# A change to a kernel

A Trainium2 kernel in Tile. Each change is traced through the code before it is run; then its result is given, and at the end why.

## The inputs

From the reference program:

~~~python
D_MODEL = 2048
BATCH = 1
SEQ = 256
DEPTH = 2
HEAD_DIM = 128
N_RET_HEADS = D_MODEL // (2 * HEAD_DIM)
N_NA_HEADS = D_MODEL // (2 * HEAD_DIM)
N_DIFF_HEADS = D_MODEL // (2 * HEAD_DIM)
N_X_HEADS = 4
X_HEAD_DIM = 128
N_MEM = 256
GRID_W = 64
NA_WIN_ROWS = 8
NA_WIN_COLS = 16
RET_CHUNK = 128
ATTN_BLOCK = 128
FFN_HIDDEN = -((-8 * D_MODEL) // (3 * 256)) * 256
RMS_EPS = 1e-6
kernel_name = "hybrid_retention_na_diffattn_encoder"
~~~

The reference program's inputs, by name, type and shape:

~~~text
x: float32 [1, 256, 2048]
mem: float32 [1, 256, 2048]
norm_mix_g: float32 [2, 2048]
norm_xattn_g: float32 [2, 2048]
norm_mem_g: float32 [2, 2048]
norm_ffn_g: float32 [2, 2048]
w_in_ab: float32 [1, 2048, 7168]
ret_decay_fwd: float32 [1, 8]
ret_decay_bwd: float32 [1, 8]
ret_out_g: float32 [1, 128]
na_q_g: float32 [1, 128]
na_k_g: float32 [1, 128]
na_rpb: float32 [1, 8, 15, 31]
w_out_ab: float32 [1, 2048, 2048]
w_in_c: float32 [1, 2048, 6144]
diff_q_g: float32 [1, 128]
diff_k_g: float32 [1, 128]
lambda_q1: float32 [1, 128]
lambda_k1: float32 [1, 128]
lambda_q2: float32 [1, 128]
lambda_k2: float32 [1, 128]
diff_out_g: float32 [1, 256]
w_out_c: float32 [1, 2048, 2048]
w_xq: float32 [2, 2048, 512]
w_xkv: float32 [2, 2048, 1024]
w_xo: float32 [2, 512, 2048]
xq_g: float32 [2, 128]
xk_g: float32 [2, 128]
w_ffn_in: float32 [2, 2048, 11264]
w_ffn_out: float32 [2, 5632, 2048]
~~~

## The kernel

This version passes the check below.

~~~python
import math
from collections import deque
from contextlib import ExitStack
import concourse.bass as bass
import concourse.tile as tile
from concourse import mybir
from concourse._compat import with_exitstack
from concourse.masks import make_identity
F32 = mybir.dt.float32
F32R = mybir.dt.float32r
AF = mybir.ActivationFunctionType
ALU = mybir.AluOpType
AX = mybir.AxisListType
P = 128
D = 2048
T = 256
HD = 128
NB = 512
HID = 5632
EPS = 1e-6
SCALE = HD ** -0.5
LAM_INIT = 0.8 - 0.6 * math.exp(-0.3 * 1)
NEG = -1e30
LAND, MOVE = 2, 5
FFN_GROUPS = ((0, 4), (4, 8), (8, 11))
OPENING = {2: (2, 3), 4: (-1,), 6: (4, 5), 8: (-2,), 10: (6, 7), 12: (-3,), 14: (-4,)}
class Side:
    CAP = 5
    def __init__(self):
        self.tasks = []
        self.now = 0
        self.units = 0
    def add(self, gen, wait=0, cond=None):
        task = {"gen": gen, "at": self.now + wait, "cond": cond, "done": False, "on": False}
        self.tasks.append(task)
        return task
    def _step(self, task):
        task["on"] = True
        try:
            w = next(task["gen"])
            d, task["cond"] = w if isinstance(w, tuple) else (w, None)
            task["at"] = self.now + d
        except StopIteration:
            task["done"] = True
            self.tasks.remove(task)
    def _ready(self, task):
        started = task["on"] or sum(t["on"] for t in self.tasks) < self.CAP
        return started and (task["cond"] is None or task["cond"]())
    def pump(self, n=1):
        self.now += 1
        self.units += 1
        for _ in range(n):
            for task in self.tasks:
                if task["at"] <= self.now and self._ready(task):
                    self._step(task)
                    break
    def drain(self, targets):
        for target in list(targets):
            while not target["done"]:
                ready = [t for t in self.tasks[:self.tasks.index(target) + 1] if self._ready(t)]
                best = min(ready, key=lambda t: t["at"])
                self.now = max(self.now, best["at"])
                self._step(best)
@with_exitstack
def trunk_kernel(
    ctx: ExitStack,
    tc: tile.TileContext,
    x, mem, x_t, mem_t, gains,
    w_in_ab, dec_f, dec_b, rpb_rows, w_out_ab,
    w_in_c, lq1, lk1, lq2, lk2, w_out_c,
    w_xq, w_xkv, w_xo, w_ffn_in, w_ffn_out,
    out,
):
    nc = tc.nc
    def pool(name, bufs, **kw):
        return ctx.enter_context(tc.tile_pool(name=name, bufs=bufs, **kw))
    const = pool("const", 1)
    big = pool("big", 1)
    rawp = pool("rawp", 3)
    hip = pool("hip", 3)
    lop = pool("lop", 3)
    qk = pool("qk", 1)
    vp = pool("vp", 2)
    pp = pool("pp", 2)
    zp = pool("zp", 4)
    sqp = pool("sqp", 1)
    m8 = pool("m8", 1)
    att = pool("att", 7)
    sm = pool("sm", 4)
    dram = pool("dram", 4, space=bass.MemoryType.DRAM)
    ps_acc = pool("ps_acc", 2, space=bass.MemoryType.PSUM)
    ps_t = pool("ps_t", 2, space=bass.MemoryType.PSUM)
    ps_a = pool("ps_a", 2, space=bass.MemoryType.PSUM)
    x_sb = const.tile([P, 2, D], F32, name="x_sb")
    x_v = x[0].rearrange("(t p) d -> p t d", p=P)
    def load_x(b):
        nc.sync.dma_start(x_sb[:, :, b * NB:(b + 1) * NB], x_v[:, :, b * NB:(b + 1) * NB])
    gcol = const.tile([P, P + 11], F32, name="gcol")
    nc.scalar.dma_start(gcol, gains)
    xts = {}
    def load_xt(u):
        xts[u] = att.tile([P, 2, T], F32, tag="att", name="xt")
        nc.sync.dma_start(xts[u], x_t[:, 2 * u:2 * u + 2])
    load_xt(0)
    ident = const.tile([P, P], F32, name="ident")
    make_identity(nc, ident)
    mhalf = const.tile([P, 16], F32, name="mhalf")
    nc.gpsimd.memset(mhalf, -0.5)
    warm = const.tile([P, 1], F32, name="warm")
    nc.scalar.activation(warm, mhalf[:, 0:1], AF.Exp)
    tdiff = const.tile([P, 2, T], F32, name="tdiff")
    nc.gpsimd.iota(tdiff, pattern=[[-P, 2], [1, T]], base=0, channel_multiplier=-1,
                   allow_small_or_imprecise_dtypes=True)
    tabs = tdiff
    wmask = const.tile([P, 64], F32, name="wmask")
    nc.gpsimd.memset(wmask, 0.0)
    for q in range(2):
        lo_v, hi_v = wmask[64 * q:64 * q + 64, 0:48], wmask[64 * q:64 * q + 64, 16:64]
        nc.gpsimd.affine_select(lo_v, lo_v, pattern=[[1, 48]], compare_op=ALU.is_ge,
                                fill=NEG, base=8, channel_multiplier=-1)
        nc.gpsimd.affine_select(hi_v, hi_v, pattern=[[-1, 48]], compare_op=ALU.is_ge,
                                fill=NEG, base=7 - 16, channel_multiplier=1)
    lg = const.tile([P, 16], F32, name="lg")
    nlg = const.tile([P, 16], F32, name="nlg")
    lam = const.tile([P, 1], F32, name="lam")
    c_ret, c_naq, c_nak, c_dq, c_dk, c_do, c_xq, c_xk = 0, 1, 2, 3, 4, 5, 7, 9
    hcol = gcol[:, P:]
    def gain(i, layer, k):
        c = i * 32 + layer * 16 + k
        return gcol[:, c:c + 1]
    def head_gain(c):
        return hcol[:, c:c + 1]
    def params():
        for c, n, f in ((c_naq, 1, SCALE), (c_dq, 1, SCALE), (c_xq, 2, SCALE), (c_do, 2, 1.0 - LAM_INIT)):
            nc.vector.tensor_scalar(hcol[:, c:c + n], hcol[:, c:c + n], f, None, op0=ALU.mult)
        return
        yield
    def decays():
        dec = sm.tile([P, 16], F32, name="dec")
        nc.scalar.dma_start(dec[:, 0:8], dec_f.broadcast_to([P, 8]))
        nc.scalar.dma_start(dec[:, 8:16], dec_b.broadcast_to([P, 8]))
        e_t = sm.tile([P, 16], F32, name="e_t")
        z_t = sm.tile([P, 16], F32, name="z_t")
        z2 = sm.tile([P, 16], F32, name="z2")
        pl = sm.tile([P, 16], F32, name="pl")
        nc.vector.scalar_tensor_tensor(out=e_t, in0=dec, scalar=-1.0, in1=dec, op0=ALU.mult, op1=ALU.min)
        nc.scalar.activation(e_t, e_t, AF.Exp)
        nc.vector.tensor_scalar(z_t, e_t, 2.0, None, op0=ALU.add)
        nc.vector.reciprocal(z_t, z_t)
        nc.vector.tensor_mul(z_t, z_t, e_t)
        nc.vector.tensor_mul(z2, z_t, z_t)
        nc.vector.tensor_scalar(pl, z2, 2.0 / 17.0, 2.0 / 15.0, op0=ALU.mult, op1=ALU.add)
        for n in (13, 11, 9, 7, 5, 3, 1):
            nc.vector.tensor_mul(pl, pl, z2)
            nc.vector.tensor_scalar(pl, pl, 2.0 / n, None, op0=ALU.add)
        nc.vector.tensor_mul(pl, pl, z_t)
        nc.vector.tensor_scalar(nlg, dec, -1.0, 0.0, op0=ALU.mult, op1=ALU.max)
        nc.vector.tensor_add(nlg, nlg, pl)
        nc.vector.tensor_scalar(lg, nlg, -1.0, None, op0=ALU.mult)
        return
        yield
    def lambdas():
        lrow = att.tile([P, 4, HD], F32, tag="att", name="lrow")
        for i, l in enumerate((lq1, lk1, lq2, lk2)):
            nc.scalar.dma_start(lrow[:, i, :], l.broadcast_to([P, HD]))
        lprod = att.tile([P, 2, HD], F32, tag="att", name="lprod")
        lsum = sm.tile([P, 2], F32, name="lsum")
        lr = lrow.rearrange("p (a b) d -> p a b d", b=2)
        nc.vector.tensor_tensor(lprod, lr[:, :, 0, :], lr[:, :, 1, :], op=ALU.mult)
        nc.vector.tensor_reduce(lsum, lprod, axis=AX.X, op=ALU.add)
        nc.scalar.activation(lsum, lsum, AF.Exp)
        nc.vector.scalar_tensor_tensor(out=lam, in0=lsum[:, 1:2], scalar=-1.0, in1=lsum[:, 0:1],
                                       op0=ALU.mult, op1=ALU.add)
        nc.vector.tensor_scalar(lam, lam, LAM_INIT, None, op0=ALU.add)
        return
        yield
    def pair(which, name):
        hi = big.tile([P, 16, T], F32R, tag=f"{which}h", name=f"{name}h")
        lo = big.tile([P, 16, T], F32R, tag=f"{which}l", name=f"{name}l")
        return hi, lo
    side = Side()
    K4 = (0, 512, 1024, 1536)
    KT4 = (0, 4, 8, 12)
    LOOK = 2
    def woven(nblocks, nu, early, lead=2):
        head = [(b, u) for b in range(lead) for u in range(early)]
        head += [(b, u) for b in range(lead) for u in range(early, nu)]
        return head + [(b, u) for b in range(lead, nblocks) for u in range(nu)]
    def by_rows(nblocks, lead):
        head = [(b, 2 * c + u) for c in range(4) for b in range(lead) for u in range(2)]
        return head + [(b, u) for b in range(lead, nblocks) for u in range(8)]
    plan = []
    def phase(w2, rows, cols, order=None):
        nu = 2 * len(rows)
        plan.append((w2, rows, cols, order or [(b, u) for b in range(len(cols)) for u in range(nu)]))
    four = tuple(b * NB for b in range(4))
    cols_ab = [c + gi * NB for gi in range(2) for c in (4096, 5120, 6144)]
    cols_ab += [c + gi * NB for gi in range(2) for c in (0, 1024, 2048)] + [3072, 3072 + NB]
    cols_c = [c + b * NB for b in range(4) for c in (0, 2048, 4096)]
    start = [(b, 2 * c + u) for c in range(4) for b in range(2) for u in range(2)]
    start += [(b, u) for b in range(2, len(cols_ab)) for u in range(8)]
    for layer in range(2):
        j = layer // 2
        if layer % 2 == 0:
            phase(w_in_ab[j], K4, cols_ab, start)
            phase(w_out_ab[j], (1024, 1536, 0, 512), four, woven(4, 8, 6))
        else:
            phase(w_in_c[j], K4, cols_c, woven(len(cols_c), 8, 6))
            phase(w_out_c[j], K4, four, woven(4, 8, 6))
        phase(w_xkv[layer], K4, (0,))
        phase(w_xq[layer], K4, (0,))
        phase(w_xkv[layer], K4, (NB,))
        phase(w_xo[layer], (0,), four, woven(4, 2, 1))
        for g0, g1 in FFN_GROUPS:
            n = 2 * (g1 - g0)
            cols = [c + b * NB for b in range(g0, g1) for c in (0, HID)]
            phase(w_ffn_in[layer], K4, cols, by_rows(n, 4) if g0 == 0 else None)
            phase(w_ffn_out[layer], tuple(b * NB for b in range(g0, g1)), four, woven(4, n, n - 2))
    units = [(i, b, u) for i, ph in enumerate(plan) for b, u in ph[3]]
    ahead = deque()
    raws = {}
    at = {"unit": 0, "phase": 0}
    def prepare():
        i, b, u = units[at["unit"]]
        w2, rows, cols, _ = plan[i]
        c, h = u // 2, u % 2
        if (i, b, c) not in raws:
            raw = raws[i, b, c] = rawp.tile([P, 4, NB], F32, name="raw")
            src = w2[rows[c]:rows[c] + 512, cols[b]:cols[b] + NB].rearrange("(k p) n -> p k n", p=P)
            if at["unit"] == 0:
                nc.sync.dma_start(raw[:, 0:2], src[:, 0:2])
                load_xt(1)
                nc.sync.dma_start(raw[:, 2:4], src[:, 2:4])
            else:
                nc.sync.dma_start(raw, src)
            for what in OPENING.get(at["unit"], ()):
                (load_xt if what >= 0 else load_x)(what if what >= 0 else -1 - what)
        raw = raws[i, b, c]
        if h:
            del raws[i, b, c]
        wh = hip.tile([P, 2, NB], F32R, name="wh")
        wl = lop.tile([P, 2, NB], F32R, name="wl")
        for j in ((0, 1), (1, 2)) if at["unit"] == 0 else ((0, 2),):
            js, rs = slice(*j), slice(2 * h + j[0], 2 * h + j[1])
            nc.scalar.copy(wh[:, js], raw[:, rs])
            nc.vector.tensor_sub(wl[:, js], raw[:, rs], wh[:, js])
        ahead.append((wh, wl))
        at["unit"] += 1
    def gemm(kts, src, epi, gate=None, steps=1, wide=False):
        hi, lo = src
        w2, rows, cols, order = plan[at["phase"]]
        at["phase"] += 1
        nu = 2 * len(rows)
        accs, left = {}, {}
        for b, u in order:
            side.drain((gate or {}).get(u, ()))
            if b not in accs:
                pools = ((ps_acc, f"acc{t}") for t in range(2))
                if wide and b in (2, 3):
                    pools = ((ps_t, "pt"), (ps_t, "pt")) if b == 2 else ((ps_a, "pa"), (ps_a, "pa"))
                accs[b] = [q.tile([P, NB], F32, tag=tag, name=f"acc{t}") for t, (q, tag) in enumerate(pools)]
                left[b] = nu
            while len(ahead) <= LOOK and at["unit"] < len(units):
                prepare()
            wh, wl = ahead.popleft()
            acc = accs[b]
            first, left[b] = left[b] == nu, left[b] - 1
            last = left[b] == 0
            for t in range(2):
                ts = slice(t * P, (t + 1) * P)
                for j in range(2):
                    kt = kts[u // 2] + 2 * (u % 2) + j
                    nc.tensor.matmul(acc[t], lhsT=hi[:, kt, ts], rhs=wh[:, j], start=first and j == 0, stop=False)
                    nc.tensor.matmul(acc[t], lhsT=hi[:, kt, ts], rhs=wl[:, j], start=False, stop=False)
                    nc.tensor.matmul(acc[t], lhsT=lo[:, kt, ts], rhs=wh[:, j], start=False, stop=last and j == 1)
            if last:
                epi(b, acc)
            side.pump(steps)
    def rsqrt_mean(dst, ss, n):
        w = dst.shape[-1] if len(dst.shape) == 2 else dst.shape[1] * dst.shape[2]
        nc.vector.tensor_scalar(dst, ss, 1.0 / n, EPS, op0=ALU.mult, op1=ALU.add)
        mh = mhalf[:, :w]
        if len(dst.shape) == 3:
            mh = mh.rearrange("p (a b) -> p a b", b=dst.shape[2])
        nc.gpsimd.tensor_tensor(dst, dst, mh, op=ALU.pow)
    def square_sum(dst, src):
        junk = sqp.tile([P, NB], F32, tag="sq", name="junk")
        nc.scalar.activation(junk, src, AF.Square, accum_out=dst)
    def turn(srcs, u):
        pt = ps_t.tile([P, 2, T], F32, tag="pt", name="pt")
        for j in range(2):
            for t in range(2):
                c = (2 * u + j) * P
                nc.tensor.transpose(pt[:, j, t * P:(t + 1) * P], srcs[t][:, c:c + P], ident)
        return pt
    def gained(dst, kt, src, g):
        hi, lo = dst[0][:, kt], dst[1][:, kt]
        nc.scalar.activation(hi, src, AF.Copy, scale=g)
        nc.vector.scalar_tensor_tensor(out=lo, in0=src, scalar=g, in1=hi.bitcast(F32),
                                       op0=ALU.mult, op1=ALU.subtract)
    def feed_turned(dst, u, src, gi, layer):
        for j in range(2):
            k = 2 * u + j
            gained(dst, k, src[:, j], gain(gi, layer, k))
    def feed_first(dst, u):
        feed_turned(dst, u, xts.pop(u), 0, 0)
        return
        yield
    def block_sums(srcs, b, ssr):
        for t in range(2):
            square_sum(ssr[0][:, t, b:b + 1], srcs[t])
        if b == 3:
            finish_rstd(ssr)
        return
        yield
    def finished(tasks):
        tasks = list(tasks)
        return lambda: all(t["done"] for t in tasks)
    def regroup(srcs, room=""):
        if room == "m8":
            both = m8.tile([P, 2, 4 * T], F32, tag="m8", name="zz")
            zt, zT = both[:, 0], both[:, 1]
        elif room:
            zt, zT = (qk.tile([P, 4 * T], F32, tag=room + x, name="zz") for x in "hl")
        else:
            zt, zT = (vp.tile([P, 4 * T], F32, tag="v" + x, name="zz") for x in "hl")
        zt = zt.rearrange("p (j k t b) -> p j k t b", j=4, k=4, t=2)
        for t in range(2):
            nc.vector.transpose(zt[:, :, :, t], srcs[t].rearrange("p (k j a) -> p j k a", j=4, a=32))
        zd = dram.tile([4, 32, 4, T], F32, name="zd")
        nc.sync.dma_start(zd.rearrange("i a j n -> (i a) (j n)"), zt.rearrange("p j k t b -> p (j k t b)"))
        yield LAND
        for j in range(4):
            nc.gpsimd.dma_start(zT[32 * j:32 * j + 32].rearrange("a (i n) -> a i n", i=4),
                                zd[:, :, j].rearrange("i a n -> a i n"))
        yield MOVE - LAND
        return zT.rearrange("p (i k t b) -> p i k t b", i=4, k=4, t=2)
    def feed_turns(dst, b, u, srcs, gi, layer, ssr):
        pt = turn(srcs, u)
        for j in range(2):
            k = 4 * b + 2 * u + j
            gained(dst, k, pt[:, j], gain(gi, layer, k))
        square_sum(ssr[0][:, u, b:b + 1], srcs[u])
        return
        yield
    def feed(dst, b, srcs, gi, layer, ssr, room):
        for t in range(2):
            square_sum(ssr[0][:, t, b:b + 1], srcs[t])
        if b == 3:
            finish_rstd(ssr)
        zT = yield from regroup(srcs, room)
        for k in range(4):
            g = gain(gi, layer, 4 * b + k)
            hi, lo = (x[:, 4 * b + k].rearrange("p (t i b) -> p t i b", t=2, i=4) for x in dst)
            src = zT[:, :, k].rearrange("p i t b -> p t i b")
            nc.scalar.activation(hi, src, AF.Copy, scale=g)
            for t in range(2):
                nc.vector.scalar_tensor_tensor(out=lo[:, t], in0=src[:, t], scalar=g, in1=hi[:, t].bitcast(F32),
                                               op0=ALU.mult, op1=ALU.subtract)
    def feed_x(dst, b, gi, layer, ssr, room=""):
        return [side.add(feed(dst, b, x_block(b), gi, layer, ssr, room))] * 2
    def split(hi, lo, src):
        nc.scalar.copy(hi, src)
        nc.vector.tensor_sub(lo, src, hi)
    def product(out, lhs, rhs, start, stop):
        (lh, ll), (rh, rl) = lhs, rhs
        nc.tensor.matmul(out, lhsT=lh, rhs=rh, start=start, stop=False)
        nc.tensor.matmul(out, lhsT=lh, rhs=rl, start=False, stop=False)
        nc.tensor.matmul(out, lhsT=ll, rhs=rh, start=False, stop=stop)
    def part(pair, *index):
        return tuple(x[(slice(None),) + index] for x in pair)
    def gained_pair(dst, src, g):
        hi, lo = dst
        nc.scalar.activation(hi, src, AF.Copy, scale=g)
        dims = "p a b -> p (a b)"
        nc.vector.scalar_tensor_tensor(
            out=lo.rearrange(dims), in0=src.rearrange(dims), scalar=g, in1=hi.bitcast(F32).rearrange(dims),
            op0=ALU.mult, op1=ALU.subtract)
    def evac(acc, rstd):
        zs = []
        for t in range(2):
            z = zp.tile([P, NB], F32, tag="z", name="z")
            nc.scalar.activation(z, acc[t], AF.Copy, scale=rstd[0][:, t:t + 1])
            zs.append(z)
        return zs
    def heads_T(zs, dst, g):
        for u in range(2):
            pt = turn(zs, u)
            gained_pair(part(dst, slice(2 * u, 2 * u + 2)), pt, g)
            if u == 0:
                yield 0
    def head_sums(srcs):
        ss = sm.tile([P, 2, 4], F32, name="ss")
        for t in range(2):
            sq = sqp.tile([P, NB], F32, tag="sq", name="sq")
            nc.scalar.activation(sq, srcs[t], AF.Square)
            nc.vector.tensor_reduce(ss[:, t, :], sq.rearrange("p (h d) -> p h d", d=HD), axis=AX.X, op=ALU.add)
        return ss
    def head_scale(dst, src, rr, t):
        nc.vector.tensor_tensor(dst.rearrange("p (h d) -> p h d", d=HD), src.rearrange("p (h d) -> p h d", d=HD),
                                rr[:, t, :].unsqueeze(2).broadcast_to([P, 4, HD]), op=ALU.mult)
    def turned(name):
        return tuple(qk.tile([P, 4, T], F32R, name=name + x) for x in "hl")
    def normed_T(acc, rstd, gc, name, wait=4):
        r1, r2 = rstd
        ss = head_sums(acc)
        rr = sm.tile([P, 2, 4], F32, name="rr")
        nc.vector.tensor_tensor(ss, ss, r2.unsqueeze(2).broadcast_to([P, 2, 4]), op=ALU.mult)
        rsqrt_mean(rr, ss, HD)
        nc.vector.tensor_tensor(rr, rr, r1.unsqueeze(2).broadcast_to([P, 2, 4]), op=ALU.mult)
        zs = []
        for t in range(2):
            z = zp.tile([P, NB], F32, tag="z", name="z")
            head_scale(z, acc[t], rr, t)
            zs.append(z)
        d = turned(name)
        return d, side.add(heads_T(zs, d, head_gain(gc)), wait)
    def plain_T(acc, rstd, name, mul):
        zs = evac(acc, rstd)
        d = turned(name)
        return d, side.add(heads_T(zs, d, mul), 3)
    def prepared(g):
        return lambda: all(n in g and g[n]["done"] for n in ("tq", "tk"))
    def tokens(acc, rstd):
        d = tuple(vp.tile([P, 2, NB], F32, name="v" + x).bitcast(F32R) for x in "hl")
        for t in range(2):
            hi, lo = part(d, t)
            r = rstd[0][:, t:t + 1]
            nc.scalar.activation(hi, acc[t], AF.Copy, scale=r)
            nc.vector.scalar_tensor_tensor(out=lo, in0=acc[t], scalar=r, in1=hi.bitcast(F32),
                                           op0=ALU.mult, op1=ALU.subtract)
        return d
    def plain_tokens(acc, rstd):
        d = vp.tile([P, 2, NB], F32, name="vh")
        for t in range(2):
            nc.scalar.activation(d[:, t], acc[t], AF.Copy, scale=rstd[0][:, t:t + 1])
        return d
    def scores(lhs, rhs, h):
        ps = ps_a.tile([P, 2, T], F32, tag="pa", name="pa_s")
        for t in range(2):
            product(ps[:, t], part(lhs, h, slice(t * P, (t + 1) * P)), part(rhs, h), True, True)
        return ps
    def att_pair(src):
        d = tuple(pp.tile([P, 2, T], F32R, name="p" + x) for x in "hl")
        split(*d, src)
        return d
    def softmax_exp(src, pr):
        mx = sm.tile([P, 2], F32, name="mx")
        se = sm.tile([P, 2], F32, name="se")
        rc = sm.tile([P, 2], F32, name="rc")
        nc.vector.tensor_reduce(mx, src, axis=AX.X, op=ALU.max, negate=True)
        for t in range(2):
            nc.scalar.activation(pr[:, t], src[:, t], AF.Exp, bias=mx[:, t:t + 1], accum_out=se[:, t:t + 1])
        nc.vector.reciprocal(rc, se)
        return rc
    def transpose_p(pr):
        pt = ps_t.tile([P, 2, T], F32, tag="pt", name="pt")
        for s in range(2):
            for t in range(2):
                nc.tensor.transpose(pt[:, s, t * P:(t + 1) * P], pr[:, t, s * P:(s + 1) * P], ident)
        return att_pair(pt)
    def attend(g, h, dst, kt, bias=None):
        ps = scores(g["q"], g["k"], h)
        pr = att.tile([P, 2, T], F32, tag="att", name="pr")
        if bias is not None:
            bv = bias[:, h].rearrange("p t (r c) -> p (t r) c", c=64)
            nc.vector.tensor_tensor(bv, bv, wmask.unsqueeze(1).broadcast_to([P, 8, 64]), op=ALU.add)
            nc.vector.tensor_tensor(pr, ps, bias[:, h], op=ALU.add)
        rc = softmax_exp(ps if bias is None else pr, pr)
        for t in range(2):
            nc.vector.tensor_scalar(pr[:, t], pr[:, t], rc[:, t:t + 1], None, op0=ALU.mult)
        yield g.get("wait", 4)
        pT = transpose_p(pr)
        yield 1, lambda: "v" in g
        v = g["v"]
        po = ps_a.tile([P, T], F32, tag="pa", name="pa_o")
        for s in range(2):
            product(po, part(v, s, slice(h * HD, (h + 1) * HD)), part(pT, s), s == 0, s == 1)
        split(dst[0][:, kt], dst[1][:, kt], po)
    def na_bias(j, gi, g, behind=None):
        bias = g["bias"] = m8.tile([P, 4, 2, T], F32, tag="m8", name="bias")
        if behind is not None:
            nc.gpsimd.tensor_copy(bias[:, 0, :, 0:8], behind.rearrange("p (t c) -> p t c", t=2))
        for t in range(2):
            for q in range(2):
                qr = 2 * t + q
                src = rpb_rows[j, gi * 4:gi * 4 + 4, :, 3 - qr:7 - qr, :]
                nc.gpsimd.dma_start(bias[64 * q:64 * q + 64, :, t, :], src.rearrange("h p r c -> p h (r c)"))
        return
        yield
    def ret_head(g, h, hd):
        dm = att.tile([P, 2, T], F32, tag="att", name="dm")
        nc.vector.tensor_scalar(dm, tdiff, nlg[:, 8 + hd:9 + hd], None, op0=ALU.mult)
        nc.vector.scalar_tensor_tensor(
            out=dm.rearrange("p s t -> p (s t)"), in0=tdiff.rearrange("p s t -> p (s t)"),
            scalar=lg[:, hd:hd + 1], in1=dm.rearrange("p s t -> p (s t)"), op0=ALU.mult, op1=ALU.min)
        nc.scalar.activation(dm, dm, AF.Exp)
        ps = scores(g["k"], g["q"], h)
        nc.vector.tensor_tensor(dm, ps, dm, op=ALU.mult)
        yield 3, lambda: "v" in g
        v = g["v"]
        po = ps_a.tile([P, 2, HD], F32, tag="pa", name="pa_r")
        for t in range(2):
            for s in range(2):
                nc.tensor.matmul(po[:, t], lhsT=dm[:, s, t * P:(t + 1) * P],
                                 rhs=v[:, s, h * HD:(h + 1) * HD], start=s == 0, stop=s == 1)
        nc.vector.tensor_copy(g["ro"][:, :, h * HD:(h + 1) * HD], po)
        g["n"] += 1
        if g["n"] == 4:
            ro = [g["ro"][:, t, :] for t in range(2)]
            ss = head_sums(ro)
            rr = sm.tile([P, 2, 4], F32, name="rr")
            rsqrt_mean(rr, ss, HD)
            for t in range(2):
                head_scale(ro[t], ro[t], rr, t)
    def gate_T(zs, oT, kt, g):
        for u in range(2):
            pt = turn(zs, u)
            gained_pair(part(oT, slice(kt + 2 * u, kt + 2 * u + 2)), pt, g)
            yield 0
    def retention_na(j, hT, rstd, oT, gate):
        groups = [{"n": 0} for gi in range(4)]
        groups[0]["tb"] = side.add(na_bias(j, 0, groups[0], hT[0][:, 4, 0:16].bitcast(F32)), 6)
        tails = []
        def epi(b, acc):
            if b < 12:
                gi, part = b // 3, b % 3
                g = groups[gi]
                if gi < 2:
                    if part == 0:
                        g["q"], g["tq"] = normed_T(acc, rstd, c_naq + j, "qT")
                    elif part == 1:
                        g["k"], g["tk"] = normed_T(acc, rstd, c_nak + j, "kT")
                        side.drain([g["tb"], small[0]])
                        heads = [side.add(attend(g, h, oT, 8 + gi * 4 + h, bias=g["bias"]), cond=prepared(g))
                                 for h in range(4)]
                        if gi == 0:
                            groups[1]["tb"] = side.add(na_bias(j, 1, groups[1]), cond=finished(heads))
                    else:
                        g["v"] = tokens(acc, rstd)
                elif part == 0:
                    side.drain(small)
                    g["q"], g["tq"] = plain_T(acc, rstd, "qT", 1.0)
                elif part == 1:
                    g["k"], g["tk"] = plain_T(acc, rstd, "kT", SCALE)
                    if gi == 2:
                        ro = m8.tile([P, 2, 2, NB], F32, tag="m8", name="ro")
                        groups[2]["ro"], groups[3]["ro"] = ro[:, 0], ro[:, 1]
                    g["tasks"] = [side.add(ret_head(g, h, (gi - 2) * 4 + h), cond=prepared(g)) for h in range(4)]
                else:
                    g["v"] = plain_tokens(acc, rstd)
            else:
                gi = b - 12
                g = groups[2 + gi]
                side.drain(g["tasks"])
                zs = []
                for t in range(2):
                    sg = zp.tile([P, NB], F32, tag="z", name="sg")
                    nc.scalar.activation(sg, acc[t], AF.Silu, scale=rstd[0][:, t:t + 1])
                    nc.vector.tensor_mul(sg, sg, g["ro"][:, t, :])
                    zs.append(sg)
                tails.append(side.add(gate_T(zs, oT, gi * 4, head_gain(c_ret + j)), 2))
        gemm(KT4, hT, epi, gate=gate)
        side.drain(tails[:1])
        return {6: tails}
    def diff_head(g, hh, h, j, oT):
        slope = 2.0 ** (-8.0 * (h + 1) / 8)
        prs = []
        for m in range(2):
            ps = scores(g["q"], g["k"], 2 * hh + m)
            pr = att.tile([P, 2, T], F32, tag="att", name="pr")
            nc.vector.scalar_tensor_tensor(
                out=pr.rearrange("p s t -> p (s t)"), in0=tabs.rearrange("p s t -> p (s t)"),
                scalar=-slope, in1=ps.rearrange("p s t -> p (s t)"), op0=ALU.mult, op1=ALU.add)
            prs.append((pr, softmax_exp(pr, pr)))
            if m == 0:
                yield 0
        (p0, r0), (p1, r1) = prs
        nc.vector.tensor_scalar(r1, r1, lam[:, 0:1], None, op0=ALU.mult)
        for t in range(2):
            nc.vector.tensor_scalar(p1[:, t], p1[:, t], r1[:, t:t + 1], None, op0=ALU.mult)
            nc.vector.scalar_tensor_tensor(out=p0[:, t], in0=p0[:, t], scalar=r0[:, t:t + 1], in1=p1[:, t],
                                           op0=ALU.mult, op1=ALU.subtract)
        yield 3
        aT = transpose_p(p0)
        yield 1, lambda: "v" in g
        v = g["v"]
        po = ps_a.tile([P, 2, T], F32, tag="pa", name="pa_d")
        for t in range(2):
            for s in range(2):
                product(po[:, t], part(aT, s, slice(t * P, (t + 1) * P)), part(v, s, slice(hh * T, (hh + 1) * T)),
                        s == 0, s == 1)
        do = att.tile([P, 2, T], F32, tag="att", name="do")
        ss = sm.tile([P, 2], F32, name="ssd")
        rr = sm.tile([P, 2], F32, name="rrd")
        for t in range(2):
            junk = sqp.tile([P, NB], F32, tag="sq", name="junk")
            nc.scalar.activation(junk[:, :T], po[:, t], AF.Square, accum_out=ss[:, t:t + 1])
        rsqrt_mean(rr, ss, T)
        for t in range(2):
            nc.vector.tensor_scalar(do[:, t], po[:, t], rr[:, t:t + 1], None, op0=ALU.mult)
        yield 2
        pt = ps_t.tile([P, 2, T], F32, tag="pt", name="pt")
        for e in range(2):
            for t in range(2):
                nc.tensor.transpose(pt[:, e, t * P:(t + 1) * P], do[:, t, e * P:(e + 1) * P], ident)
        for e in range(2):
            gained(oT, 2 * h + e, pt[:, e], head_gain(c_do + 2 * j + e))
    def diff_attention(j, hT, rstd, oT, gate):
        groups = [{} for _ in range(4)]
        def epi(i, acc):
            b, part = i // 3, i % 3
            g = groups[b]
            if part == 0:
                g["q"], g["tq"] = normed_T(acc, rstd, c_dq + j, "qT")
            elif part == 1:
                g["k"], g["tk"] = normed_T(acc, rstd, c_dk + j, "kT")
                g["tasks"] = [side.add(diff_head(g, hh, 2 * b + hh, j, oT), cond=prepared(g)) for hh in range(2)]
            else:
                g["v"] = tokens(acc, rstd)
        gemm(KT4, hT, epi, gate=gate)
        for b in range(3):
            side.drain(groups[b]["tasks"])
        return {6: groups[3]["tasks"]}
    def new_ss(name):
        return (sm.tile([P, 2, 4], F32, name=name), sm.tile([P, 2], F32, name=name + "r"),
                sm.tile([P, 2], F32, name=name + "q"))
    def finish_rstd(ssr):
        ss, rstd, r2 = ssr
        nc.vector.tensor_reduce(r2, ss, axis=AX.X, op=ALU.add)
        rsqrt_mean(rstd, r2, D)
        nc.vector.tensor_mul(r2, rstd, rstd)
    def x_block(b):
        return [x_sb[:, t, b * NB:(b + 1) * NB] for t in range(2)]
    def add_x(acc, b):
        for t, xb in enumerate(x_block(b)):
            nc.vector.tensor_tensor(xb, acc[t], xb, op=ALU.add)
    which = "AB"
    hT = pair(which[0], "hT")
    ssr = new_ss("ssx")
    tasks = [side.add(feed_first(hT, u), 2 * u - 2, lambda u=u: u in xts) for u in range(8)]
    sums = [side.add(block_sums(x_block(b), b, ssr), 7 + 2 * b) for b in range(4)]
    small = [side.add(params(), 8), side.add(decays(), 40), side.add(lambdas(), 42)]
    def by_unit(tasks):
        return {u: tasks[u:u + 1] for u in range(8)}
    gate = by_unit(tasks)
    gate[7] = gate[7] + sums
    mssr = (const.tile([P, 2, 4], F32, name="ssm"), const.tile([P, 2], F32, name="ssmr"),
            const.tile([P, 2], F32, name="ssmq"))
    for layer in range(2):
        j = layer // 2
        A, B = which
        oT = pair(B, "oT")
        if layer % 2 == 0:
            gate = retention_na(j, hT, ssr[1:], oT, gate)
            kts = (8, 12, 0, 4)
        else:
            nc.vector.scalar_tensor_tensor(out=tabs, in0=tdiff, scalar=-1.0, in1=tdiff, op0=ALU.mult, op1=ALU.max)
            gate = diff_attention(j, hT, ssr[1:], oT, gate)
            kts = KT4
        mT = pair(A, "mT")
        m_v = mem[0].rearrange("(t p) d -> p t d", p=P)
        def mem_block(b):
            if layer == 0:
                mb = [att.tile([P, NB], F32, tag="att", name="mb") for _ in range(2)]
                for t in range(2):
                    nc.sync.dma_start(mb[t], m_v[:, t, b * NB:(b + 1) * NB])
            mts = [att.tile([P, 2, T], F32, tag="att", name="mt") for _ in range(2)]
            for u in range(2):
                nc.sync.dma_start(mts[u], mem_t[:, 4 * b + 2 * u:4 * b + 2 * u + 2])
            yield 2
            for u in range(2):
                feed_turned(mT, 2 * b + u, mts[u], 2, layer)
                yield 1
            if layer == 0:
                if b == 3:
                    side.drain(mtasks[:3])
                yield from block_sums(mb, b, mssr)
        mtasks = [side.add(mem_block(b)) for b in range(4)]
        gemm(kts, oT, lambda b, acc: add_x(acc, b), gate=gate)
        side.drain(mtasks)
        hT = pair(B, "hTx")
        ssr = new_ss("ssx")
        tasks = [t for b in range(4) for t in feed_x(hT, b, 1, layer, ssr, ("", "", "qT", "m8")[b])]
        g = {"wait": 3}
        def epi_k(b, acc):
            g["k"], g["tk"] = normed_T(acc, mssr[1:], c_xk + layer, "kT")
        def epi_q(b, acc):
            g["q"], g["tq"] = normed_T(acc, ssr[1:], c_xq + layer, "qT")
        def epi_v(b, acc):
            g["v"] = tokens(acc, mssr[1:])
        gemm(KT4, mT, epi_k)
        gemm(KT4, hT, epi_q, gate=by_unit(tasks))
        xo = m8.tile([P, 2, 4, T], F32R, tag="m8", name="xo")
        xo = (xo[:, 0], xo[:, 1])
        heads = [side.add(attend(g, h, xo, h), cond=prepared(g)) for h in range(4)]
        gemm(KT4, mT, epi_v, steps=2)
        hT = pair(B, "hTf")
        ssr = new_ss("ssx")
        tasks = []
        def epi_xo(b, acc):
            add_x(acc, b)
            if b == 0:
                tasks.extend(side.add(feed_turns(hT, b, u, x_block(b), 3, layer, ssr), u) for u in range(2))
            else:
                tasks.extend(feed_x(hT, b, 3, layer, ssr, ("", "", "qT", "kT")[b]))
        gemm((0,), xo, epi_xo, gate={0: heads[:2], 1: heads[2:]}, steps=2)
        gate = by_unit(tasks)
        def act_T(aT, zs, kt):
            zT = yield from regroup(zs)
            for t in range(2):
                split(*(x[:, kt:kt + 4, t * P:(t + 1) * P].rearrange("p k (i b) -> p k i b", i=4) for x in aT),
                      zT[:, :, :, t].rearrange("p i k b -> p k i b"))
        for g0, g1 in FFN_GROUPS:
            aT = pair(A, "aT")
            n = g1 - g0
            sgs, atasks = {}, []
            def epi_in(i, acc):
                blk = i // 2
                r1 = ssr[1]
                if i % 2 == 0:
                    sgs[blk] = [zp.tile([P, NB], F32, tag="z", name="sg") for _ in range(2)]
                    for t in range(2):
                        nc.scalar.activation(sgs[blk][t], acc[t], AF.Silu, scale=r1[:, t:t + 1])
                    return
                for t in range(2):
                    nc.vector.scalar_tensor_tensor(out=sgs[blk][t], in0=acc[t], scalar=r1[:, t:t + 1],
                                                   in1=sgs[blk][t], op0=ALU.mult, op1=ALU.mult)
                atasks.append(side.add(act_T(aT, sgs[blk], 4 * blk)))
            gemm(KT4, hT, epi_in, gate=gate, wide=g0 == 0)
            gate = None
            kts = tuple(4 * b for b in range(n))
            last = g1 == 11
            side.drain(atasks[:-1])
            if last and layer == 0:
                hN = pair(B, "hT")
                ssn = new_ss("ssx")
                tasks = []
            def epi_out(b, acc):
                add_x(acc, b)
                if last and layer == 0:
                    tasks.extend(feed_x(hN, b, 0, 1, ssn))
                elif last:
                    for t, xb in enumerate(x_block(b)):
                        nc.scalar.dma_start(out[0][t * P:(t + 1) * P, b * NB:(b + 1) * NB], xb)
            gemm(kts, aT, epi_out, gate={2 * n - 2: atasks[-1:]})
        if layer == 0:
            hT, ssr = hN, ssn
            gate = by_unit(tasks)
        which = which[::-1]
_INS = ["x", "mem", "x_t", "mem_t", "gains",
        "w_in_ab", "ret_decay_fwd", "ret_decay_bwd", "na_rpb", "w_out_ab",
        "w_in_c", "lambda_q1", "lambda_k1", "lambda_q2", "lambda_k2", "w_out_c",
        "w_xq", "w_xkv", "w_xo", "w_ffn_in", "w_ffn_out"]
def kernel(**inputs):
    import numpy as _np
    import concourse.bacc as _bacc
    from concourse.bass_utils import run_bass_kernel_spmd as _run
    nc = _bacc.Bacc("TRN2", target_bir_lowering=False, num_devices=1)
    given = {name: _np.asarray(a) for name, a in inputs.items()}
    for name in ("x", "mem"):
        given[f"{name}_t"] = given[name][0].T.reshape(16, P, T).transpose(1, 0, 2)
    given["gains"] = _np.concatenate(
        [given[n].reshape(-1, P) for n in ("norm_mix_g", "norm_xattn_g", "norm_mem_g", "norm_ffn_g", "ret_out_g",
                                           "na_q_g", "na_k_g", "diff_q_g", "diff_k_g", "diff_out_g", "xq_g",
                                           "xk_g")]).T
    arrays, args = {}, []
    for name in _INS:
        a = given[name]
        if name == "na_rpb":
            a = _np.pad(a[:, :, 4:11], ((0, 0), (0, 0), (0, 0), (48, 48)))
            a = _np.stack([a[..., 63 - c:127 - c] for c in range(64)], axis=2)
        a = arrays[f"in_{name}"] = _np.ascontiguousarray(a)
        args.append(nc.dram_tensor(f"in_{name}", a.shape, mybir.dt.from_np(a.dtype), kind="ExternalInput").ap())
    args.append(nc.dram_tensor("out_0", (1, T, D), F32, kind="ExternalOutput").ap())
    with tile.TileContext(nc) as tc:
        trunk_kernel(tc, *args)
    r = _run(nc, [arrays], core_ids=[0])
    return r.results[0]["out_0"]
~~~

## The check

Each version is built for the chip and then run in the instruction-level simulator with its race detector on. The run must end, and the outputs must be finite and agree with the reference within bounds. A version can fail by a data race, a semaphore race, a deadlock, NaN or inf, wrong values, a read of memory that it has not written, or a refusal by the build. The simulator fills memory that was never written with NaN and refuses most reads of bytes that still belong to an earlier tile. Tile gives a tile its slot at its first write; tiles of one tag take their slots in the order in which the code first writes them, while other ready work may be reordered; a deadlock over slots is found when the kernel is built. The race detector takes semaphore waits and drains, with what follows from them, as order. Queue order serves between TensorE's matmuls and transposes, except in the row-tile case below; on another engine it does not order a compute instruction's write after an earlier compute instruction's read, whatever the distance. It also counts as data races, when nothing orders them, two engines on one PSUM bank and 32-partition quadrant, reads included; two matmuls from different row tiles of one tiling mode into one bank and quadrant; and two Pool instructions in which different Q7 cores both read or both write the same 16 partitions, the cores being counted from each operand's start partition. A wait on an engine's compute instruction covers its earlier compute instructions. Most reads of SBUF or PSUM bytes last written under another tensor's name are refused, padding included.

## Change 1, to the kernel above

~~~diff
--- before.py
+++ after.py
@@ -189,6 +189,15 @@
     def by_rows(nblocks, lead):
         head = [(b, 2 * c + u) for c in range(4) for b in range(lead) for u in range(2)]
         return head + [(b, u) for b in range(lead, nblocks) for u in range(8)]
+    def by_pairs(nblocks, lead):
+        seq = by_rows(lead, lead) if lead else []
+        for b in range(lead, nblocks, 2):
+            std = [(b + x, 2 * c + h) for c in (1, 2, 3) for x in range(2) for h in range(2)]
+            seq += std[:2]
+            for p in range(7):
+                seq += [(b, ("seven", p)), std[2 + p]]
+            seq += std[9:]
+        return seq
     plan = []
     def phase(w2, rows, cols, order=None):
         nu = 2 * len(rows)
@@ -214,14 +223,48 @@
         for g0, g1 in FFN_GROUPS:
             n = 2 * (g1 - g0)
             cols = [c + b * NB for b in range(g0, g1) for c in (0, HID)]
-            phase(w_ffn_in[layer], K4, cols, by_rows(n, 4) if g0 == 0 else None)
+            phase(w_ffn_in[layer], K4, cols, by_pairs(n, 4 if g0 == 0 else 0))
             phase(w_ffn_out[layer], tuple(b * NB for b in range(g0, g1)), four, woven(4, n, n - 2))
     units = [(i, b, u) for i, ph in enumerate(plan) for b, u in ph[3]]
+    sevens = {}
+    for n, (i, b, u) in enumerate(units):
+        if u == ("seven", 0):
+            sevens[n - 6], sevens[n - 4] = (i, b, 0), (i, b, 1)
     ahead = deque()
     raws = {}
     at = {"unit": 0, "phase": 0}
+    seven_raw = {}
+    def load_seven(i, b, x):
+        w2, rows, cols, _ = plan[i]
+        raw = seven_raw[x] = qk.tile([P, 4, NB], F32, tag=("qT", "kT")[x], name="raw7")
+        nc.sync.dma_start(raw, w2[rows[0]:rows[0] + 512, cols[b + x]:cols[b + x] + NB].rearrange(
+            "(k p) n -> p k n", p=P))
+    def prepare_seven(p):
+        (b11, b21), (b12, b22) = ((r[:, :, j] for j in range(2)) for r in (
+            seven_raw[x].rearrange("p (h j) n -> p h j n", j=2) for x in range(2)))
+        t1, t3, t2, t4 = b11, b12, b22, b21
+        src = (b11, b22, b21, t1, t3, t2, t4)[p]
+        wh = hip.tile([P, 2, NB], F32R, name="wh")
+        wl = lop.tile([P, 2, NB], F32R, name="wl")
+        nc.scalar.copy(wh, src)
+        nc.vector.tensor_sub(wl, src, wh)
+        if p == 0:
+            nc.vector.tensor_sub(t1, b12, b11)
+        elif p == 1:
+            nc.vector.tensor_sub(t3, b22, b12)
+        elif p == 3:
+            nc.vector.tensor_sub(t2, b22, t1)
+        elif p == 4:
+            nc.vector.tensor_sub(t4, b21, t2)
+        ahead.append((wh, wl))
+        at["unit"] += 1
     def prepare():
         i, b, u = units[at["unit"]]
+        if at["unit"] in sevens:
+            load_seven(*sevens[at["unit"]])
+        if isinstance(u, tuple):
+            prepare_seven(u[1])
+            return
         w2, rows, cols, _ = plan[i]
         c, h = u // 2, u % 2
         if (i, b, c) not in raws:
@@ -246,7 +289,10 @@
             nc.vector.tensor_sub(wl[:, js], raw[:, rs], wh[:, js])
         ahead.append((wh, wl))
         at["unit"] += 1
-    def gemm(kts, src, epi, gate=None, steps=1, wide=False):
+    BANKS = (((ps_acc, "acc0"), (ps_acc, "acc1")) * 2, ((ps_t, "pt"),) * 2 + ((ps_a, "pa"),) * 2)
+    def bank(place, name):
+        return place[0].tile([P, NB], F32, tag=place[1], name=name)
+    def gemm(kts, src, epi, gate=None, steps=1, wide=False, sums=None):
         hi, lo = src
         w2, rows, cols, order = plan[at["phase"]]
         at["phase"] += 1
@@ -254,7 +300,12 @@
         accs, left = {}, {}
         for b, u in order:
             side.drain((gate or {}).get(u, ()))
-            if b not in accs:
+            pair = sums is not None and b >= (4 if wide else 0)
+            home = (b // 2 + (not wide)) % 2
+            if pair and b not in accs:
+                accs[b] = [bank(BANKS[home][2 * (b % 2) + t], f"acc{t}") for t in range(2)]
+                left[b] = 6
+            elif b not in accs:
                 pools = ((ps_acc, f"acc{t}") for t in range(2))
                 if wide and b in (2, 3):
                     pools = ((ps_t, "pt"), (ps_t, "pt")) if b == 2 else ((ps_a, "pa"), (ps_a, "pa"))
@@ -263,6 +314,9 @@
             while len(ahead) <= LOOK and at["unit"] < len(units):
                 prepare()
             wh, wl = ahead.popleft()
+            if isinstance(u, tuple):
+                seven(u[1], b, accs, (wh, wl), src, sums, BANKS[1 - home])
+                continue
             acc = accs[b]
             first, left[b] = left[b] == nu, left[b] - 1
             last = left[b] == 0
@@ -273,9 +327,51 @@
                     nc.tensor.matmul(acc[t], lhsT=hi[:, kt, ts], rhs=wh[:, j], start=first and j == 0, stop=False)
                     nc.tensor.matmul(acc[t], lhsT=hi[:, kt, ts], rhs=wl[:, j], start=False, stop=False)
                     nc.tensor.matmul(acc[t], lhsT=lo[:, kt, ts], rhs=wh[:, j], start=False, stop=last and j == 1)
+            if pair:
+                combine(b, u)
             if last:
-                epi(b, acc)
+                epi(b, acc, *((combined[b % 2],) if pair else ()))
             side.pump(steps)
+    pure, combined = {}, {}
+    def seven(p, b, accs, weights, src, sums, places):
+        wh, wl = weights
+        name = ("p1", "p3", "p2", "p5", "p7", "p6", "p4")[p]
+        if name in ("p1", "p5", "p7", "p6"):
+            acc = pure[name] = bank(places[("p1", "p5", "p7", "p6").index(name)], name)
+        else:
+            acc = {"p2": accs[b][0], "p4": accs[b][1], "p3": accs[b + 1][0]}[name]
+        for h in range(2):
+            k, t = {"p1": (0, 0), "p2": (1, 0), "p4": (1, 1)}.get(name, (0, 0))
+            if name in ("p1", "p2", "p4"):
+                lh, ll = (x[:, 2 * h + k, t * P:(t + 1) * P] for x in src)
+            else:
+                lh, ll = (x[:, {"p5": 0, "p6": 1, "p7": 2, "p3": 3}[name]] for x in sums[h])
+            own = name in pure
+            nc.tensor.matmul(acc, lhsT=lh, rhs=wh[:, h], start=own and h == 0, stop=False)
+            nc.tensor.matmul(acc, lhsT=lh, rhs=wl[:, h], start=False, stop=False)
+            nc.tensor.matmul(acc, lhsT=ll, rhs=wh[:, h], start=False, stop=own and h == 1)
+    def combine(b, u):
+        def add(dst, acc, other):
+            nc.vector.tensor_tensor(dst, acc, other, op=ALU.add)
+        def new():
+            return att.tile([P, NB], F32, tag="att", name="us")
+        if (b % 2, u) == (1, 2):
+            first = new()
+            nc.scalar.copy(first, pure["p1"])
+            combined[0] = [first]
+        elif (b % 2, u) == (1, 5):
+            u2, v = new(), new()
+            add(u2, pure["p6"], combined[0][0])
+            add(v, pure["p5"], u2)
+            combined[0].append(u2)
+            combined[1] = [v]
+        elif (b % 2, u) == (0, 6):
+            u3 = combined[0][1]
+            add(u3, pure["p7"], u3)
+            w = new()
+            add(w, pure["p5"], u3)
+            combined[1].append(w)
+            pure.clear()
     def rsqrt_mean(dst, ss, n):
         w = dst.shape[-1] if len(dst.shape) == 2 else dst.shape[1] * dst.shape[2]
         nc.vector.tensor_scalar(dst, ss, 1.0 / n, EPS, op0=ALU.mult, op1=ALU.add)
@@ -321,7 +417,8 @@
             both = m8.tile([P, 2, 4 * T], F32, tag="m8", name="zz")
             zt, zT = both[:, 0], both[:, 1]
         elif room:
-            zt, zT = (qk.tile([P, 4 * T], F32, tag=room + x, name="zz") for x in "hl")
+            both = qk.tile([P, 2, 4 * T], F32, tag=room, name="zz")
+            zt, zT = both[:, 0], both[:, 1]
         else:
             zt, zT = (vp.tile([P, 4 * T], F32, tag="v" + x, name="zz") for x in "hl")
         zt = zt.rearrange("p (j k t b) -> p j k t b", j=4, k=4, t=2)
@@ -335,14 +432,25 @@
                                 zd[:, :, j].rearrange("i a n -> a i n"))
         yield MOVE - LAND
         return zT.rearrange("p (i k t b) -> p i k t b", i=4, k=4, t=2)
-    def feed_turns(dst, b, u, srcs, gi, layer, ssr):
+    def feed_turns(dst, b, u, srcs, gi, layer, ssr, sums):
         pt = turn(srcs, u)
         for j in range(2):
             k = 4 * b + 2 * u + j
             gained(dst, k, pt[:, j], gain(gi, layer, k))
         square_sum(ssr[0][:, u, b:b + 1], srcs[u])
-        return
-        yield
+        yield 0
+        a = att.tile([P, 2, T], F32, tag="att", name="parts")
+        for j in range(2):
+            nc.scalar.activation(a[:, j], pt[:, j], AF.Copy, scale=gain(gi, layer, 4 * b + 2 * u + j))
+        (a11, a21), (a12, a22) = ((a[:, j, t * P:(t + 1) * P] for t in range(2)) for j in range(2))
+        s = att.tile([P, 4, P], F32, tag="att", name="sums")
+        s1, s2, s3, s4 = (s[:, n] for n in range(4))
+        nc.vector.tensor_tensor(s1, a21, a22, op=ALU.add)
+        nc.vector.tensor_tensor(s2, s1, a11, op=ALU.subtract)
+        nc.vector.tensor_tensor(s3, a11, a21, op=ALU.subtract)
+        nc.vector.tensor_tensor(s4, a12, s2, op=ALU.subtract)
+        sums[u] = tuple(pp.tile([P, 4, P], F32R, tag="p" + x, name="s" + x) for x in "hl")
+        split(*sums[u], s)
     def feed(dst, b, srcs, gi, layer, ssr, room):
         for t in range(2):
             square_sum(ssr[0][:, t, b:b + 1], srcs[t])
@@ -400,7 +508,8 @@
         nc.vector.tensor_tensor(dst.rearrange("p (h d) -> p h d", d=HD), src.rearrange("p (h d) -> p h d", d=HD),
                                 rr[:, t, :].unsqueeze(2).broadcast_to([P, 4, HD]), op=ALU.mult)
     def turned(name):
-        return tuple(qk.tile([P, 4, T], F32R, name=name + x) for x in "hl")
+        both = qk.tile([P, 2, 4, T], F32R, tag=name, name=name)
+        return both[:, 0], both[:, 1]
     def normed_T(acc, rstd, gc, name, wait=4):
         r1, r2 = rstd
         ss = head_sums(acc)
@@ -698,10 +807,11 @@
         hT = pair(B, "hTf")
         ssr = new_ss("ssx")
         tasks = []
+        sums = {}
         def epi_xo(b, acc):
             add_x(acc, b)
             if b == 0:
-                tasks.extend(side.add(feed_turns(hT, b, u, x_block(b), 3, layer, ssr), u) for u in range(2))
+                tasks.extend(side.add(feed_turns(hT, b, u, x_block(b), 3, layer, ssr, sums), u) for u in range(2))
             else:
                 tasks.extend(feed_x(hT, b, 3, layer, ssr, ("", "", "qT", "kT")[b]))
         gemm((0,), xo, epi_xo, gate={0: heads[:2], 1: heads[2:]}, steps=2)
@@ -715,9 +825,13 @@
             aT = pair(A, "aT")
             n = g1 - g0
             sgs, atasks = {}, []
-            def epi_in(i, acc):
+            def epi_in(i, acc, more=None):
                 blk = i // 2
                 r1 = ssr[1]
+                if more:
+                    for t in range(2):
+                        nc.vector.tensor_tensor(more[t], acc[t], more[t], op=ALU.add)
+                    acc = more
                 if i % 2 == 0:
                     sgs[blk] = [zp.tile([P, NB], F32, tag="z", name="sg") for _ in range(2)]
                     for t in range(2):
@@ -727,7 +841,7 @@
                     nc.vector.scalar_tensor_tensor(out=sgs[blk][t], in0=acc[t], scalar=r1[:, t:t + 1],
                                                    in1=sgs[blk][t], op0=ALU.mult, op1=ALU.mult)
                 atasks.append(side.add(act_T(aT, sgs[blk], 4 * blk)))
-            gemm(KT4, hT, epi_in, gate=gate, wide=g0 == 0)
+            gemm(KT4, hT, epi_in, gate=gate, wide=g0 == 0, sums=sums)
             gate = None
             kts = tuple(4 * b for b in range(n))
             last = g1 == 11
~~~

### Trace

1. The hunks, in order.
- `by_pairs`: new unit order for `w_ffn_in`, with seven-product units `(b, ("seven", p))`.
- The `phase` call: uses `by_pairs`. `sevens` maps unit n-6 and unit n-4 to loads.
- `load_seven`, `prepare_seven`: 8 KiB tiles in `qk` tags `qT`/`kT`; `hip`/`lop` tiles; in-place DVE differences.
- `prepare`: dispatches the new units.
- `gemm`: `BANKS`, `bank`, `left[b] = 6` for pairs, calls to `seven`, `combine`, and `epi` with a third argument.
- `seven`, `combine`: PSUM tags acc0/acc1, pt, pa; `att` tiles "us".
- `regroup`, `turned`: one `qk` tile of 8 KiB in place of two of 4 KiB.
- `feed_turns`: `att` tiles "parts" and "sums", `pp` tiles ph/pl stored in `sums[u]`.
- `epi_in`, `epi_xo`: new arguments.

2. Order. With b=4, `std` begins (4,2),(4,3),(5,2),(5,3),(4,4),(4,5),(5,4),(5,5),(4,6), then (4,7),(5,6),(5,7). The sequence is (4,2),(4,3),p0,(5,2),p1,(5,3),p2,(4,4),p3,(4,5),p4,(5,4),p5,(5,5),p6,(4,6),(4,7),(5,6),(5,7): 19 units. Product p1 (name "p3") writes `accs[b + 1][0]`, allocated at (5,2), so it exists. Name "p4" comes at p6, before (4,7) closes block 4. The order holds.

3. Do the `qk` loads meet tiles still in use? p0 sits at index 2 of a pair and p6 at 14; the next p0 is at 21, its loads at 15 and 17. Both follow the last conversion of the former raw7. The first pair of group 0 has 32 units before it, after the regroup and attention uses of qT/kT. `turned` takes 2*4*256*4 = 8 KiB, as the old two tags together did, and raw7 takes 4*512*4 = 8 KiB. No slot cycle and no growth.

4. PSUM tags. Wide: blocks 0,1 take acc0/acc1; 2 takes pt twice; 3 takes pa twice. Pair 4: home = (2+0)%2 = 0, so acc0/acc1; pure products go to pt,pt,pa,pa. Pair 6 exchanges them. In the narrow phases home for b=0 is 1 (pt/pa), which the idle side tasks do not need: `act_T` turns data on VectorE. Eight banks suffice, and each pure tile is read in `combine` before its slot is wanted again. `feed_turns` holds pt across `yield 0`, but its tasks are gated at units 0 and 1, before block 2 is allocated.

5. `att` and `pp`. Each pair needs first, u2, v, w: four of seven slots, consumed by the epilogues before the next pair's `first`. `sums[0]`, `sums[1]` hold both `pp` slots through the FFN, where `att_pair` is not called. Sizes are 4*128*4 = 2 KiB, equal to the old tiles. Closed, so a deadlock is not seen.

6. Legality. The combining adds have one PSUM input and one SBUF input; `nc.scalar.copy(first, pure["p1"])` reads PSUM. The Trainium skill's PSUM page permits one PSUM tensor input to a VectorE instruction, which all of these keep. No Pool instruction or DMA touches PSUM.

7. Accumulation flags. Does the first matmul into a pair's bank clear the written bits? The kept line is `first, left[b] = left[b] == nu, left[b] - 1`, with `nu = 2 * len(rows)` = 2*4 = 8. The new branch sets `left[b] = 6`. At (4,2): 6 == 8 is false, so `start=first and j == 0` is False. At the later units left is 5, 4, ..., 1, never 8. "p2", "p4" and "p3" pass start only when `own`, which is False for them. So no matmul into `accs[4]` or `accs[5]` carries start, in any pair. Last is right: left reaches 0 at (4,7).

8. What does that leave? The skill's PSUM page says that a matmul without `first_mm` adds where the bit is set, and that, transposes of 1- or 2-byte elements apart, only another such start clears bits. acc0/acc1 were last filled by blocks 0 and 1, whose matmuls set all 512 columns' bits over 128 partitions. Block 4 therefore adds onto the finished values of an earlier block. For pair 6 the pt/pa slots hold the pure products of pair 4. The result is finite and wrong. Whether the simulator instead counts the accumulate as a refused read of an earlier tile's bytes is not settled by the printed text; the instruction names the bank only as its output.

9. B blocks. `(b11, b21), (b12, b22) = ((r[:, :, j] for j in range(2)) for r in (...))`. Which `r` does the first inner generator see? Python's unpack draws both inner generators from the outer one, and checks for exhaustion, before it unpacks either. The inner ones read `r` from the shared cell when they run, so both see the last, `seven_raw[1]`. Hence b11 is b12 and b21 is b22. At p0 `tensor_sub(t1, b12, b11)` writes zeros over the very block it read. `seven_raw[0]` is loaded and never read, so rows 0 to 511 of the even column block never enter.

10. A blocks. `(a11, a21), (a12, a22) = ((a[:, j, ...] for t in range(2)) for j in range(2))` has the same shape: both inner generators see j=1. a11 equals a12 and a21 equals a22. s3 should be A11-A21 and becomes A12-A22; s1 becomes twice A22. The seven products no longer combine into the matrix product. All bytes read here were written by the ScalarE copies, so this too is finite.

11. Would the algebra be right otherwise? P1 = A11·B11, P2 = A12·B21, P6 = S2·T2, P5 = S1·T1, P7 = S3·T3 and the adds of `combine` follow Winograd's form, so this is a real kernel, not a stub.

12. Synchronisation. In-place differences on raw7 follow the ScalarE copy and DVE subtraction through tracked tile dependencies, and the aliased views are of the same tile, so the order stands. No race is found.

13. Weighing. Two faults are certain on every schedule: missing start in all pair banks (steps 7, 8), and late-bound views (steps 9, 10). Both corrupt the FFN hidden activations by amounts far above rounding, and residual adds carry them to the output. The forecast is wrong finite values; the chief alternative is a refused accumulate onto an earlier tile's bank.

Verdict before the run: it gives wrong values (chance of passing: 3 in 100).

### Result

The version read memory that it had not written, or went out of bounds.

~~~text
RuntimeError: Attempt to read data for psum tensor acc0_5194 (id: 137) accessed memory that's potentially conflicting with
  - acc0_4570 (line 312, id: 129)
~~~

## Trying a fix

Step 7 found it: `left[b] = 6` never equals `nu`, 8, so acc0_5194, likely block 4's, accumulates without start onto acc0_4570, allocated at line 312, the non-pair branch. Pair blocks must start at 6. Steps 9 and 10's late-bound views need eager inner lists.

~~~diff
--- before.py
+++ after.py
@@ -241,5 +241,5 @@
             "(k p) n -> p k n", p=P))
     def prepare_seven(p):
-        (b11, b21), (b12, b22) = ((r[:, :, j] for j in range(2)) for r in (
+        (b11, b21), (b12, b22) = ([r[:, :, j] for j in range(2)] for r in (
             seven_raw[x].rearrange("p (h j) n -> p h j n", j=2) for x in range(2)))
         t1, t3, t2, t4 = b11, b12, b22, b21
@@ -319,5 +319,5 @@
                 continue
             acc = accs[b]
-            first, left[b] = left[b] == nu, left[b] - 1
+            first, left[b] = left[b] == (6 if pair else nu), left[b] - 1
             last = left[b] == 0
             for t in range(2):
@@ -443,5 +443,5 @@
         for j in range(2):
             nc.scalar.activation(a[:, j], pt[:, j], AF.Copy, scale=gain(gi, layer, 4 * b + 2 * u + j))
-        (a11, a21), (a12, a22) = ((a[:, j, t * P:(t + 1) * P] for t in range(2)) for j in range(2))
+        (a11, a21), (a12, a22) = ([a[:, j, t * P:(t + 1) * P] for t in range(2)] for j in range(2))
         s = att.tile([P, 4, P], F32, tag="att", name="sums")
         s1, s2, s3, s4 = (s[:, n] for n in range(4))
~~~

Units (b, 2) and (b + 1, 2) now start all four banks of a pair before p2, p3 and p4 add to them. Lists bind each block at once, so the seven products give Winograd's sums, with T4 negated and added. Tile counts and sizes stay. The main risks are a hidden ordering fault around the pt held across a yield or raw7, now that both raw7 tiles are read, and rounding in the sums; both look small. Chance of passing: 87 in 100.

The patched version passed the check.

The run confirms the three edits together: no refused read, and outputs within bounds. No run tested the start edit or either list edit alone, and the patched version was not run on a chip. The patch cures the fault; it adds no wait by hand and gives up no part of the change. The printed code shows no other place to mend: the remaining generators are not nested in this way.

## Why change 1 failed

By the check, most reads of bytes last written under another tensor's name are refused, and a matmul without `start` reads its output where the written bits are set. Before the change every block began at `nu`, so its first matmul raised `start`. By the Trainium skill's PSUM page such an addition onto stale data raises no error, so a chip would give wrong numbers (not run).

The trace in hindsight. Steps 7 and 8 found the cause, but step 8 closed with "not settled by the printed text". It treated the bank as an output only, and its "The result is finite and wrong" did not hold for this run, which ended at a refused read with no result. Step 8 itself had said that the matmul adds onto the finished values of an earlier block, and such an addition reads them. With the check's rule on bytes written under another tensor's name, this gives the refusal before any output exists to compare.

Step 13 then ranked wrong values first, although the refusal comes at an accumulate without start into a pair bank.

The second fault, in steps 9 and 10, is real by Python's binding rules. The failing run stopped with a message that does not concern it, so its effect on values was not run. The patched version does not have it, because its inner lists are built at once.

To carry over. When a change gives an accumulator a new unit count, recompute the comparison that raises `start` as well as the one that ends the group. If a matmul without `start` reaches columns of a reused PSUM bank whose written bits are still set and whose bytes the new tile has not yet written, forecast a refused read of the earlier tile before wrong values.
